# A change to a kernel

A Trainium2 kernel in Tile. Each change is traced through the code before it is run; then its result is given, and at the end why.

## The inputs

From the reference program:

~~~python
D_MODEL = 1024
BATCH = 1
SEQ = 512
DEPTH = 2
N_MIXERS = 2
N_A_LAYERS = (DEPTH + 1) // 2
N_B_LAYERS = DEPTH // 2
DIL_CONFIGS = ((128, 1), (512, 4), (2048, 16))
N_GROUPS = len(DIL_CONFIGS)
A_HEADS = 8
A_HEAD_DIM = 128
A_WIDTH = A_HEADS * A_HEAD_DIM
A_QKV_COLS = 3 * N_GROUPS * A_WIDTH
B_HEADS = 8
Q_LORA = 256
KV_LORA = 128
NOPE_DIM = 128
ROPE_DIM = 64
V_DIM = 128
QK_DIM = NOPE_DIM + ROPE_DIM
B_IN_COLS = Q_LORA + KV_LORA + ROPE_DIM
D_FF = 4 * D_MODEL
ROPE_THETA = 10000.0
EPS = 1e-6
Q_BLOCK = 128
NEG_FILL = -1e30
kernel_name = "hybrid_dilated_mla_encoder"
_drawn_inputs = setup_inputs
def setup_inputs(seed: int = 0) -> dict:
    key = jax.random.key(seed)
    ks = jax.random.split(key, 16)
    def w(k, shape, fan_in):
        return jax.random.normal(k, shape, jnp.float32) * (fan_in ** -0.5)
    def gain(k, shape):
        return 1.0 + 0.05 * jax.random.normal(k, shape, jnp.float32)
    return {
        "x": jax.random.normal(ks[0], (BATCH, SEQ, D_MODEL), jnp.float32),
        "norm_mix": gain(ks[1], (DEPTH, D_MODEL)),
        "norm_ffn": gain(ks[2], (DEPTH, D_MODEL)),
        "a_w_qkv": w(ks[3], (N_A_LAYERS, D_MODEL, A_QKV_COLS), D_MODEL),
        "a_q_gain": gain(ks[4], (N_A_LAYERS, N_GROUPS, A_HEAD_DIM)),
        "a_k_gain": gain(ks[5], (N_A_LAYERS, N_GROUPS, A_HEAD_DIM)),
        "a_w_o": w(ks[6], (N_A_LAYERS, A_WIDTH, D_MODEL), A_WIDTH),
        "b_w_in": w(ks[7], (N_B_LAYERS, D_MODEL, B_IN_COLS), D_MODEL),
        "b_q_a_gain": gain(ks[8], (N_B_LAYERS, Q_LORA)),
        "b_w_qb": w(ks[9], (N_B_LAYERS, Q_LORA, B_HEADS * QK_DIM), Q_LORA),
        "b_kv_a_gain": gain(ks[10], (N_B_LAYERS, KV_LORA)),
        "b_w_kvb": w(ks[11], (N_B_LAYERS, KV_LORA, B_HEADS * (NOPE_DIM + V_DIM)), KV_LORA),
        "b_q_gain": gain(ks[12], (N_B_LAYERS, QK_DIM)),
        "b_k_gain": gain(ks[13], (N_B_LAYERS, QK_DIM)),
        "b_w_o": w(ks[14], (N_B_LAYERS, B_HEADS * V_DIM, D_MODEL), B_HEADS * V_DIM),
        "ffn_w1": w(jax.random.fold_in(ks[15], 0), (DEPTH, D_MODEL, D_FF), D_MODEL),
        "ffn_w2": w(jax.random.fold_in(ks[15], 1), (DEPTH, D_FF, D_MODEL), D_FF),
    }
def setup_inputs(seed=0):
    import zlib
    import numpy as np
    out = dict(_drawn_inputs(seed))
    spreads = {}
    factors = {'norm_mix': 3.711,
     'a_q_gain': 8.0,
     'a_k_gain': 8.0,
     'b_q_a_gain': 8.0,
     'b_kv_a_gain': 4.39,
     'b_q_gain': 8.0,
     'b_k_gain': 8.0}
    for name, (base, spread) in spreads.items():
        noise = np.random.default_rng([zlib.crc32(name.encode()), seed]).standard_normal(out[name].shape)
        drawn = base * np.exp(spread * noise) if base else spread * noise
        out[name] = __import__('jax').numpy.asarray(drawn.astype(out[name].dtype))
    for name, factor in factors.items():
        out[name] = (out[name] * factor).astype(out[name].dtype)
    return out
~~~

## The kernel

This version passes the check below. Parts that the changes do not touch are left out, as marked.

~~~python
import math
from contextlib import ExitStack
import numpy as np
import concourse.bass as bass
import concourse.tile as tile
from concourse import mybir
from concourse._compat import with_exitstack
F32 = mybir.dt.float32
F32R = mybir.dt.float32r
AF = mybir.ActivationFunctionType
ALU = mybir.AluOpType
AX = mybir.AxisListType
PSUM = bass.MemoryType.PSUM
P = 128
S = 512
NT = S // P
D = 1024
KD = D // P
NG = 3
HA = 8
HB = 8
DH = 128
QL, KVL, RD = 256, 128, 64
QKD = DH + RD
# ... lines 25 to 29 left out
SCALE_B = 1.0 / math.sqrt(QKD)
# ... lines 31 to 35 left out
C_COSA = C_SINB + NT * 32
C_SINA = C_COSA + NT * 64
# ... lines 38 to 45 left out
C_KEEP = C_COSA
# ... lines 47 to 70 left out
def encoder_kernel(ctx: ExitStack, tc: tile.TileContext, x, norm_mix, norm_ffn, a_w_qkv, a_q_gain, a_k_gain,
# ... lines 72 to 74 left out
    V, A, G, PE = nc.vector, nc.scalar, nc.gpsimd, nc.tensor
    uid = [0]
    def nm(s):
        uid[0] += 1
        return f"{s}_{uid[0]}"
    x_v = x[0].rearrange("(m r) d -> m r d", r=NT)
    out_v = out[0].rearrange("(m r) d -> m r d", r=NT)
    cpool = ctx.enter_context(tc.tile_pool(name="cpool", bufs=1))
    big = ctx.enter_context(tc.tile_pool(name="big", bufs=1))
    wp = ctx.enter_context(tc.tile_pool(name="wp", bufs=4))
    gp = ctx.enter_context(tc.tile_pool(name="gp", bufs=1))
    st = ctx.enter_context(tc.tile_pool(name="st", bufs=6))
    acc_p = ctx.enter_context(tc.tile_pool(name="acc_p", bufs=4, space=PSUM))
# ... lines 88 to 94 stand in the diff
    def transpose(o, i):
        PE.transpose(o, i, ident)
    def rstd_of(ss, n, dim, name):
        v = st.tile([P, 8], F32, tag="rs_v", name=nm("rs_v"))
        G.tensor_scalar(v[:, :n], ss, 1.0 / dim, EPS, op0=ALU.mult, op1=ALU.add)
# ... lines 100 to 118 stand in the diff
        kt0 = 0
        for gi, g in enumerate(groups):
# ... lines 121 to 143 stand in the diff
            return [(ah, hi[:, :n], sl), (ah, lo[:, :n], sl), (al, hi[:, :n], sl)]
        return mm
# ... lines 146 to 154 stand in the diff
        for half in range(2):
            tp = tp_p.tile([P, 512], F32, tag="tp", name=nm("tp"))
            for j in range(4):
                transpose(tp[:, j * P:(j + 1) * P], xn[:, (half * 4 + j) * P:(half * 4 + j + 1) * P])
            hi = hT[:, half * 4:half * 4 + 4, 0, r * P:(r + 1) * P]
            lo = hT[:, half * 4:half * 4 + 4, 1, r * P:(r + 1) * P]
            tv = tp.rearrange("p (k t) -> p k t", k=4)
            A.activation(hi, tv, AF.Copy)
            V.tensor_tensor(lo, tv, hi.bitcast(F32), op=ALU.subtract)
    def gain_table(src, n, name):
        t = gp.tile([P, D], F32, tag="gain", name=nm(name))
        nc.sync.dma_start(t[:, :n], src.partition_broadcast(P))
        return t
    def new_hT():
# ... lines 169 to 182 stand in the diff
            tc.tile_pool(name="adram", bufs=2, space=bass.MemoryType.DRAM) as ad:
        ca = ap_.tile([P, C_ALL - C_KEEP], F32, name="ca")
        nc.sync.dma_start(ca, consts[:, C_KEEP:C_ALL])
        def cc(a, b):
            return ca[:, a - C_KEEP:b - C_KEEP]
        cosA = cc(C_COSA, C_SINA).rearrange("p (r d) -> p r d", r=NT)
        sinA = cc(C_SINA, C_M1).rearrange("p (r d) -> p r d", r=NT)
        m1, m2 = cc(C_M1, C_M2), cc(C_M2, C_M0)
        m0 = cc(C_M0, C_SEL).rearrange("p (i k) -> p i k", i=NT)
        sel, r4, sel2, i4 = cc(C_SEL, C_R4), cc(C_R4, C_SEL2), cc(C_SEL2, C_I4), cc(C_I4, C_ALL)
# ... lines 193 to 210 stand in the diff
                a4 = acc.rearrange("p (c d) -> p c d", c=4)
                a5 = acc.rearrange("p (t h d) -> p t h d", t=2, h=2)
                ss = st.tile([P, 8], F32, tag="qss", name=nm("qss"))
                junk = aw.tile([P, P], F32, tag="junk", name=nm("junk"), bufs=1)
                for c in range(4):
                    A.activation(junk, a4[:, c], AF.Square, accum_out=ss[:, c:c + 1])
                t1 = aw.tile([P, 4, DH], F32, tag="t1", name=nm("t1"))
                t2 = aw.tile([P, 4, DH], F32, tag="t2", name=nm("t2"))
                t15 = t1.rearrange("p (t h) d -> p t h d", t=2)
                t25 = t2.rearrange("p (t h) d -> p t h d", t=2)
                V.tensor_tensor(t15, a5, cosg[g][:, r].unsqueeze(2).broadcast_to([P, 2, 2, DH]), op=ALU.mult)
                for hf in range(2):
                    o_ = 64 - hf * 64
                    V.tensor_tensor(t25[:, :, :, hf * 64:hf * 64 + 64], a5[:, :, :, o_:o_ + 64],
                                    sing[g][:, r, :, o_:o_ + 64].unsqueeze(2).broadcast_to([P, 2, 2, 64]),
                                    op=ALU.mult)
                rs = rstd_of(ss[:, 0:4], 4, DH, "qrs")
                G.tensor_tensor(t1, t1, t2, op=ALU.add)
                G.tensor_tensor(t1, t1, rs.unsqueeze(2).broadcast_to([P, 4, DH]), op=ALU.mult)
                tp = tp_p.tile([P, 512], F32, tag="tp", name=nm("tp"))
                for c in range(4):
                    transpose(tp[:, c * P:(c + 1) * P], t1[:, c])
                tv = tp.rearrange("p (c t) -> p c t", c=4)
                if g == 0:
                    dst = qkT.rearrange("p c (m r) -> p c m r", r=NT)[:, :, :, r]
# ... lines 236 to 243 stand in the diff
                for part in range(2 if g == 0 else 1):
                    sc = sc_p.tile([P, 512], F32, tag="sc", name=nm("sc"))
                    pt = Pt[g][h]
                    if g == 0:
                        for ii in range(2):
                            i = 2 * part + ii
                            q_i = qT[:, i * P:(i + 1) * P]
                            PE.matmul(sc[:, ii * 256:ii * 256 + 128], lhsT=q_i, rhs=kT[:, i * P:(i + 1) * P],
                                      start=True, stop=True)
                            base, step = SEG_A[i], SEG_B[i] - SEG_A[i]
                            for s_, off in ((0, SEG_A[i]), (1, SEG_B[i])):
                                PE.matmul(sc[:, ii * 256 + 128 + 64 * s_:ii * 256 + 192 + 64 * s_], lhsT=q_i,
# ... lines 256 to 276 left out
            vt = aw.tile([P, NT, NG, DH], F32, tag="vt", name=nm("vt"))
            def evac(r, acc):
                A.activation(vt[:, r], acc[:, :384].rearrange("p (g d) -> p g d", g=NG), AF.Copy)
# ... lines 280 to 289 left out
            ps = sc_p.tile([P, 512], F32, tag="sc", name=nm("scm"))
# ... lines 291 to 295 left out
            mx = st.tile([P, 2, NT], F32, tag="mx", name=nm("mx"), bufs=2)
# ... lines 297 to 315 left out
            ps2 = sc_p.tile([P, 512], F32, tag="sc", name=nm("scm"))
# ... lines 317 to 324 left out
        def pv(b, h, Pt, vt, v0n, v0c):
            pts = []
            for g in (1, 2):
                tp = tp_p.tile([P, 512], F32, tag="tp", name=nm("tp"))
                for r in range(NT):
                    transpose(tp[:, r * P:(r + 1) * P], Pt[g][h][:, r])
                pT = aw.tile([P, 512], F32, tag="pT", name=nm("pT"), bufs=4)
# ... lines 332 to 334 left out
                tp = tp_p.tile([P, 512], F32, tag="tp", name=nm("tp"))
                for i in range(NT):
                    transpose(tp[:, i * P:(i + 1) * P], Pt[0][h][:, i, part * P:(part + 1) * P])
                pT = aw.tile([P, 512], F32, tag="pT", name=nm("pT"), bufs=4)
# ... lines 339 to 341 left out
            o = sc_p.tile([P, 512], F32, tag="sc", name=nm("sco"))
            ov = o.rearrange("p (r m) -> p r m", r=NT)
            for r in range(NT):
                for g in (1, 2):
                    PE.matmul(o[:, r * P:(r + 1) * P], lhsT=vt[:, r, g], rhs=pts[g - 1][:, r * P:(r + 1) * P],
                              start=(r == 0 and g == 1), stop=False, skip_group_check=True)
            for i in range(NT):
                for part, vv in ((0, v0n), (1, v0c)):
                    PE.matmul(ov[:, :, 32 * i:32 * i + 32], lhsT=vv[:, i, h], rhs=pts[2 + part][:, i * P:(i + 1) * P],
                              start=False, stop=(i == NT - 1 and part == 1), skip_group_check=True)
            V.tensor_copy(oT[:, 2 * b + h], o)
        for b in range(HA // 2):
# ... lines 354 to 361 stand in the diff
            v0c = ap_.tile([P, NT, 2, DH], F32, tag="v0c", name=nm("v0c"))
            nc.sync.dma_start(v0n, vd.rearrange("(i p) (h d) -> p i h d", p=P, h=2))
# ... lines 364 to 369 stand in the diff
    def project(oT_hl, w, resid, gain_src, hT_n, pool, g_name):
        gain = gain_table(gain_src, D, g_name)
        for c in range(2):
            def evac(r, acc, c=c):
                sl = resid[:, r, 512 * c:512 * c + 512]
                V.tensor_tensor(sl, sl, acc, op=ALU.add)
                if c == 1:
                    norm_tile(r, resid[:, r], gain, hT_n, pool)
            run_block(w_units(w, 512 * c, 512), [1, 1, 1, 1] if c == 0 else [4], 512, act_stationary(oT_hl, 512), evac)
    def mlp(w1, w2, hT_m, resid, pool, done):
        for half in range(2):
            a2 = pool.tile([P, 16, 2, S], F32R, tag="a2", name=nm("a2"))
# ... lines 382 to 401 stand in the diff
                    V.tensor_tensor(sl, sl, acc, op=ALU.add)
                    if half == 1 and c == 1:
                        done(r)
# ... lines 405 to 419 stand in the diff
        def done0(r):
# ... lines 421 to 428 stand in the diff
                tc.tile_pool(name="bw", bufs=2, reuse_waits="tile") as bw:
            cosB = ck[:, C_COSB:C_SINB].rearrange("p (r d) -> p r d", r=NT)
            sinB = ck[:, C_SINB:C_COSA].rearrange("p (r d) -> p r d", r=NT)
            gl = bp.tile([P, QL + KVL], F32, name="gl")
            nc.sync.dma_start(gl[:, 0:QL], b_q_a_gain[0].partition_broadcast(P))
            nc.sync.dma_start(gl[:, QL:QL + KVL], b_kv_a_gain[0].partition_broadcast(P))
            gr = bp.tile([P, 2, RD], F32, name="gr")
            gn = bp.tile([P, 2], F32, name="gn")
            for t, src in enumerate((b_q_gain, b_k_gain)):
                nc.sync.dma_start(gr[:, t], src[0, DH:QKD].partition_broadcast(P))
                nc.sync.dma_start(gn[:, t:t + 1], src[0, 0:DH].unsqueeze(1))
            cgB = bp.tile([P, NT, 2, RD], F32, name="cgB")
            sgB = bp.tile([P, NT, 2, RD], F32, name="sgB")
            for t in range(2):
                for hf in range(2):
                    gb = gr[:, t, hf * 32:hf * 32 + 32].unsqueeze(1).broadcast_to([P, NT, 32])
                    G.tensor_tensor(cgB[:, :, t, hf * 32:hf * 32 + 32], cosB, gb, op=ALU.mult)
                    G.tensor_tensor(sgB[:, :, t, hf * 32:hf * 32 + 32], sinB, gb, op=ALU.mult)
            G.tensor_scalar(sgB[:, :, :, 32:64], sgB[:, :, :, 32:64], -1.0, None, op0=ALU.mult)
            cT = bp.tile([P, 3, 2, S], F32R, name="cT")
            krr = bp.tile([P, NT, RD], F32, name="krr")
            ssr = bp.tile([P, NT], F32, name="ssr")
            def evac_lat(r, acc):
                junk = bw.tile([P, QL], F32, tag="junkb", name=nm("junkb"), bufs=1)
                ss = st.tile([P, 8], F32, tag="lss", name=nm("lss"))
                A.activation(junk, acc[:, 0:QL], AF.Square, accum_out=ss[:, 0:1])
                A.activation(junk[:, 0:KVL], acc[:, QL:QL + KVL], AF.Square, accum_out=ss[:, 1:2])
                A.activation(junk[:, 0:RD], acc[:, 384:448], AF.Square, accum_out=ssr[:, r:r + 1])
                v = st.tile([P, 8], F32, tag="rs_v", name=nm("rs_v"))
                G.tensor_scalar(v[:, 0:1], ss[:, 0:1], 1.0 / QL, EPS, op0=ALU.mult, op1=ALU.add)
                G.tensor_scalar(v[:, 1:2], ss[:, 1:2], 1.0 / KVL, EPS, op0=ALU.mult, op1=ALU.add)
                rs = st.tile([P, 8], F32, tag="lrs", name=nm("lrs"))
                G.tensor_tensor(rs[:, 0:2], v[:, 0:2], nhalf[:, 0:2], op=ALU.pow)
                cn = bw.tile([P, QL + KVL], F32, tag="cn", name=nm("cn"))
                V.scalar_tensor_tensor(cn[:, 0:QL], acc[:, 0:QL], rs[:, 0:1], gl[:, 0:QL], op0=ALU.mult, op1=ALU.mult)
                V.scalar_tensor_tensor(cn[:, QL:384], acc[:, QL:384], rs[:, 1:2], gl[:, QL:384], op0=ALU.mult,
                                       op1=ALU.mult)
                t2 = bw.tile([P, RD], F32, tag="kr2", name=nm("kr2"))
                V.tensor_tensor(krr[:, r], acc[:, 384:448], cgB[:, r, 1], op=ALU.mult)
                V.tensor_tensor(t2[:, 0:32], acc[:, 416:448], sgB[:, r, 1, 32:64], op=ALU.mult)
                V.tensor_tensor(t2[:, 32:64], acc[:, 384:416], sgB[:, r, 1, 0:32], op=ALU.mult)
                G.tensor_tensor(krr[:, r], krr[:, r], t2, op=ALU.add)
                tp = tp_p.tile([P, 512], F32, tag="tp", name=nm("tp"))
                for j in range(3):
                    transpose(tp[:, j * P:(j + 1) * P], cn[:, j * P:(j + 1) * P])
                tv = tp[:, :384].rearrange("p (k t) -> p k t", k=3)
# ... lines 475 to 578 stand in the diff
        with tc.tile_pool(name="bn", bufs=1, reuse_waits="tile") as bn:
            project(oB, b_w_o[0], resid, norm_ffn[1:2, :].rearrange("o d -> (o d)"), hT, bn, "g_ffn1")
    with tc.tile_pool(name="mlp1", bufs=1, reuse_waits="tile") as mp:
        mlp(ffn_w1[1], ffn_w2[1], hT, resid, mp, lambda r: nc.sync.dma_start(out_v[:, r, :], resid[:, r]))
_INS = ['x', 'norm_mix', 'norm_ffn', 'a_w_qkv', 'a_q_gain', 'a_k_gain', 'a_w_o', 'b_w_in', 'b_q_a_gain', 'b_w_qb',
        'b_kv_a_gain', 'b_w_kvb', 'b_q_gain', 'b_k_gain', 'b_w_o', 'ffn_w1', 'ffn_w2']
_OUTS = [((1, 512, 1024), 'float32')]
def kernel(**inputs):
    import numpy as _np
    import concourse.bacc as _bacc
    import concourse.tile as _tile
    from concourse import mybir as _mybir
    from concourse.bass_utils import run_bass_kernel_spmd as _run
    nc = _bacc.Bacc("TRN2", target_bir_lowering=False, num_devices=1)
    arrays, args = {}, []
    for name in _INS:
        a = _np.ascontiguousarray(inputs[name])
        arrays[f"in_{name}_dram"] = a
        args.append(nc.dram_tensor(f"in_{name}_dram", a.shape, _mybir.dt.from_np(a.dtype), kind="ExternalInput").ap())
    c = shape_constants()
    arrays["in_consts_dram"] = c
    args.append(nc.dram_tensor("in_consts_dram", c.shape, _mybir.dt.from_np(c.dtype), kind="ExternalInput").ap())
# ... lines 601 to 607 stand in the diff
    return got[0]
~~~

## The check

Each version is built for the chip and then run in the instruction-level simulator with its race detector on. The run must end, and the outputs must be finite and agree with the reference within bounds. A version can fail by a data race, a semaphore race, a deadlock, NaN or inf, wrong values, a read of memory that it has not written, or a refusal by the build. The simulator fills memory that was never written with NaN and refuses most reads of bytes that still belong to an earlier tile. Tile gives a tile its slot at its first write; tiles of one tag take their slots in the order in which the code first writes them, while other ready work may be reordered; a deadlock over slots is found when the kernel is built. The race detector takes semaphore waits and drains, with what follows from them, as order. Queue order serves between TensorE's matmuls and transposes, except in the row-tile case below; on another engine it does not order a compute instruction's write after an earlier compute instruction's read, whatever the distance. It also counts as data races, when nothing orders them, two engines on one PSUM bank and 32-partition quadrant, reads included; two matmuls from different row tiles of one tiling mode into one bank and quadrant; and two Pool instructions in which different Q7 cores both read or both write the same 16 partitions, the cores being counted from each operand's start partition. A wait on an engine's compute instruction covers its earlier compute instructions. Most reads of SBUF or PSUM bytes last written under another tensor's name are refused, padding included.

## Change 1, to the kernel above

~~~diff
--- before.py
+++ after.py
@@ -88,7 +88,6 @@
     tp_p = ctx.enter_context(tc.tile_pool(name="tp_p", bufs=2, space=PSUM))
     sc_p = ctx.enter_context(tc.tile_pool(name="sc_p", bufs=2, space=PSUM))
     ck = cpool.tile([P, C_KEEP], F32, name="ck")
-    nc.sync.dma_start(ck, consts[:, 0:C_KEEP])
     ident = ck[:, C_ID:C_ID + P]
     nhalf = cpool.tile([P, 8], F32, name="nhalf")
     V.memset(nhalf, -0.5)
@@ -100,19 +99,25 @@
         r = st.tile([P, 8], F32, tag=name, name=nm(name))
         G.tensor_tensor(r[:, :n], v[:, :n], nhalf[:, :n], op=ALU.pow)
         return r[:, :n]
-    def load_unit(src, nk, dims, n):
+    early = {}
+    def load_raw(src, nk, dims, n):
         raw = wp.tile([P, 2, 512], F32, tag="raw", name=nm("raw"), bufs=3)
-        hi = wp.tile([P, 2, 512], F32R, tag="whi", name=nm("whi"))
-        lo = wp.tile([P, 2, 512], F32R, tag="wlo", name=nm("wlo"))
         dst = raw[:, :nk, :n]
         if dims:
             dst = dst.rearrange("p k (t c) -> p k t c", t=dims)
-        for k in range(nk):
-            nc.sync.dma_start(dst[:, k], src[:, k])
+            for k in range(nk):
+                nc.sync.dma_start(dst[:, k], src[:, k])
+        else:
+            nc.sync.dma_start(dst, src)
+        return raw
+    def load_unit(src, nk, dims, n, key=None):
+        raw = early.pop(key) if key in early else load_raw(src, nk, dims, n)
+        hi = wp.tile([P, 2, 512], F32R, tag="whi", name=nm("whi"))
+        lo = wp.tile([P, 2, 512], F32R, tag="wlo", name=nm("wlo"))
         A.activation(hi[:, :nk, :n], raw[:, :nk, :n], AF.Copy)
         V.tensor_tensor(lo[:, :nk, :n], raw[:, :nk, :n], hi[:, :nk, :n].bitcast(F32), op=ALU.subtract)
         return hi, lo, nk
-    def run_block(units, groups, n, mm, evac, outs=NT):
+    def run_block(units, groups, n, mm, evac, outs=NT, name=None, halves=1):
         accs = [acc_p.tile([P, 512], F32, tag="acc", name=nm("acc")) for _ in range(outs)]
         total = sum(u[1] for u in units)
         ui = 0
@@ -121,23 +126,24 @@
             loaded = []
             for _ in range(g):
                 src, nk, dims = units[ui]
-                loaded.append(load_unit(src, nk, dims, n))
+                loaded.append(load_unit(src, nk, dims, n, (name, ui)))
                 ui += 1
             nkt = 0
-            for o in range(outs):
-                kt = kt0
-                for hi, lo, nk in loaded:
-                    for j in range(nk):
-                        for p_i, (lt, rt, oc) in enumerate(mm(o, kt, hi[:, j], lo[:, j])):
-                            PE.matmul(accs[o][:, oc], lhsT=lt, rhs=rt, start=(kt == 0 and p_i == 0),
-                                      stop=(kt == total - 1 and p_i % 3 == 2))
-                        kt += 1
-                nkt = kt
-                if gi == len(groups) - 1:
-                    evac(o, accs[o])
+            for hv in range(halves):
+                for o in range(outs):
+                    kt = kt0
+                    for hi, lo, nk in loaded:
+                        for j in range(nk):
+                            for p_i, (lt, rt, oc) in enumerate(mm(o, kt, hi[:, j], lo[:, j], hv)):
+                                PE.matmul(accs[o][:, oc], lhsT=lt, rhs=rt, start=(kt == 0 and p_i == 0 and hv == 0),
+                                          stop=(kt == total - 1 and p_i == 2), skip_group_check=halves > 1)
+                            kt += 1
+                    nkt = kt
+                    if gi == len(groups) - 1 and hv == halves - 1:
+                        evac(o, accs[o])
             kt0 = nkt
     def act_stationary(hT, n):
-        def mm(r, kt, hi, lo):
+        def mm(r, kt, hi, lo, hv):
             ah = hT[:, kt, 0, r * P:(r + 1) * P]
             al = hT[:, kt, 1, r * P:(r + 1) * P]
             sl = slice(0, n)
@@ -146,9 +152,9 @@
     def w_units(w, n0, n):
         v = w.rearrange("(k p) c -> p k c", p=P)
         return [(v[:, k:k + 2, n0:n0 + n], 2, None) for k in range(0, v.shape[1], 2)]
-    def norm_tile(r, src, gain_b, hT, pool):
+    def norm_tile(r, src, gain_b, hT, pool, xn_bufs=2):
         ss = st.tile([P, 8], F32, tag="nss", name=nm("nss"))
-        xn = pool.tile([P, D], F32, tag="xn", name=nm("xn"), bufs=2)
+        xn = pool.tile([P, D], F32, tag="xn", name=nm("xn"), bufs=xn_bufs)
         A.activation(xn, src, AF.Square, accum_out=ss[:, 0:1])
         rs = rstd_of(ss[:, 0:1], 1, D, "nrs")
         V.scalar_tensor_tensor(xn, src, rs, gain_b, op0=ALU.mult, op1=ALU.mult)
@@ -169,14 +175,28 @@
         return big.tile([P, KD, 2, S], F32R, tag="hT", name=nm("hT"))
     hT = new_hT()
     x16 = ctx.enter_context(tc.tile_pool(name="x16", bufs=1))
-    gain_b = gain_table(norm_mix[0:1, :].rearrange("o d -> (o d)"), D, "g_mix0")
-    with tc.tile_pool(name="n0", bufs=1, reuse_waits="tile") as n0:
-        for r in range(NT):
-            xt = n0.tile([P, D], F32, tag="xt", name=nm("xt"), bufs=4)
-            nc.sync.dma_start(xt, x_v[:, r, :])
-            norm_tile(r, xt, gain_b, hT, n0)
     w6 = a_w_qkv[0].rearrange("(k p) (t g h d) -> p k t g (h d)", p=P, t=3, g=NG, h=HA)
     w7 = a_w_qkv[0].rearrange("(k p) (t g h d) -> p k t g h d", p=P, t=3, g=NG, h=HA)
+    def qk_units(b, g):
+        return [(w6[:, k:k + 2, 0:2, g, 256 * b:256 * b + 256], 2, 2) for k in range(0, KD, 2)]
+    with tc.tile_pool(name="n0", bufs=1, reuse_waits="tile") as n0:
+        xts = [n0.tile([P, D], F32, tag="xt", name=nm("xt"), bufs=4) for r in range(NT)]
+        def load_x(r):
+            for hf in range(2):
+                nc.sync.dma_start(xts[r][:, 512 * hf:512 * hf + 512], x_v[:, r, 512 * hf:512 * hf + 512])
+        def load_w0(k):
+            early[("first", k)] = load_raw(*qk_units(0, 0)[k], 512)
+        load_x(0)
+        nc.sync.dma_start(ck, consts[:, 0:C_KEEP])
+        gain_b = gain_table(norm_mix[0:1, :].rearrange("o d -> (o d)"), D, "g_mix0")
+        load_w0(0)
+        load_x(1)
+        load_w0(1)
+        load_x(2)
+        load_x(3)
+        load_w0(2)
+        for r in range(NT):
+            norm_tile(r, xts[r], gain_b, hT, n0)
     oT = x16.tile([P, HA, S], F32, tag="x16", name="oT")
     with tc.tile_pool(name="apool", bufs=1, reuse_waits="tile") as ap_, \
             tc.tile_pool(name="aw", bufs=2, reuse_waits="tile") as aw, \
@@ -193,18 +213,17 @@
         gqk = ap_.tile([P, 2, NG * DH], F32, name="gqk")
         for t, src in enumerate((a_q_gain, a_k_gain)):
             nc.sync.dma_start(gqk[:, t, :], src[0].rearrange("g d -> (g d)").partition_broadcast(P))
-        cosg, sing = [], []
-        for g in range(NG):
+        cosg, sing = {}, {}
+        def tables(g):
             cg = ap_.tile([P, NT, 2, DH], F32, name=f"cosg{g}")
             sg = ap_.tile([P, NT, 2, DH], F32, name=f"sing{g}")
             for t in range(2):
                 for hf in range(2):
                     gb = gqk[:, t, g * DH + hf * 64:g * DH + hf * 64 + 64].unsqueeze(1).broadcast_to([P, NT, 64])
-                    G.tensor_tensor(cg[:, :, t, hf * 64:hf * 64 + 64], cosA, gb, op=ALU.mult)
-                    G.tensor_tensor(sg[:, :, t, hf * 64:hf * 64 + 64], sinA, gb, op=ALU.mult)
-            G.tensor_scalar(sg[:, :, :, 64:128], sg[:, :, :, 64:128], -1.0, None, op0=ALU.mult)
-            cosg.append(cg)
-            sing.append(sg)
+                    V.tensor_tensor(cg[:, :, t, hf * 64:hf * 64 + 64], cosA, gb, op=ALU.mult)
+                    V.scalar_tensor_tensor(sg[:, :, t, hf * 64:hf * 64 + 64], sinA, -1.0 if hf else 1.0, gb,
+                                           op0=ALU.mult, op1=ALU.mult)
+            cosg[g], sing[g] = cg, sg
         def qk_block(b, g, Pt, stats, first):
             qkT = aw.tile([P, 4, S], F32, tag="qkT", name=nm("qkT"))
             def evac(r, acc):
@@ -236,8 +255,8 @@
                 else:
                     dst = qkT[:, :, r * P:(r + 1) * P]
                 A.activation(dst, tv, AF.Copy)
-            units = [(w6[:, k:k + 2, 0:2, g, 256 * b:256 * b + 256], 2, 2) for k in range(0, KD, 2)]
-            run_block(units, [4] if first else [1] * 4, 512, act_stationary(hT, 512), evac)
+            run_block(qk_units(b, g), [4] if first else [1] * 4, 512, act_stationary(hT, 512), evac,
+                      name="first" if first else None)
             m, den, nb = stats
             for h in range(2):
                 qT, kT = qkT[:, h], qkT[:, 2 + h]
@@ -354,8 +373,14 @@
             Pt = [[ap_.tile([P, NT, 256 if g == 0 else P], F32, tag=f"P{g}{h}", name=nm("P")) for h in range(2)]
                   for g in range(NG)]
             stats = [st.tile([P, NG, 2, NT], F32, tag=f"stat{j}", name=nm("stat"), bufs=2) for j in range(3)]
-            for g in range(NG):
-                qk_block(b, g, Pt, stats, b == 0 and g == 0)
+            def qk_all():
+                for g in range(NG):
+                    if b == 0:
+                        tables(g)
+                    qk_block(b, g, Pt, stats, b == 0 and g == 0)
+            last = b == HA // 2 - 1
+            if not last:
+                qk_all()
             vd = ad.tile([S, 2 * DH], F32, tag="vd", name=nm("vd"))
             vts = [v_block(b, h, vd) for h in range(2)]
             v0n = ap_.tile([P, NT, 2, DH], F32, tag="v0n", name=nm("v0n"))
@@ -364,6 +389,9 @@
             for i in range(NT):
                 for s_, off in ((0, SEG_A[i]), (1, SEG_B[i])):
                     nc.sync.dma_start(v0c[64 * s_:64 * s_ + 64, i], vd[off:off + 64, :].rearrange("p (h d) -> p h d", h=2))
+            if last:
+                qk_all()
+                oA = new_hT()
             merge(stats, Pt)
             for h in range(2):
                 pv(b, h, Pt, vts[h], v0n, v0c)
@@ -382,20 +410,19 @@
             for grp in range(4):
                 c0 = (half * 4 + grp) * 512
                 first = half == 0 and grp == 0
-                def mm(o, kt, hi, lo, split=first):
+                def mm(o, kt, hi, lo, hv, n=256 if first else 512):
                     wh, wl = hi[:, o * P:(o + 1) * P], lo[:, o * P:(o + 1) * P]
-                    sl = slice(0, 512)
-                    hh, hl = hT_m[:, kt, 0, :], hT_m[:, kt, 1, :]
+                    sl = slice(hv * n, hv * n + n)
+                    hh, hl = hT_m[:, kt, 0, sl], hT_m[:, kt, 1, sl]
                     return [(wh, hh, sl), (wh, hl, sl), (wl, hh, sl)]
                 def evac(o, acc, grp=grp):
                     f = grp * 4 + o
-                    rl = pool.tile([P, S], F32, tag="rl", name=nm("rl"), bufs=3)
+                    rl = pool.tile([P, S], F32, tag="rl", name=nm("rl"), bufs=2)
                     A.activation(rl, acc, AF.Relu)
                     A.activation(a2[:, f, 0], rl, AF.Square)
-                    sq = pool.tile([P, S], F32, tag="sq", name=nm("sq"), bufs=2)
-                    V.tensor_tensor(sq, rl, rl, op=ALU.mult)
-                    V.tensor_tensor(a2[:, f, 1], sq, a2[:, f, 0].bitcast(F32), op=ALU.subtract)
-                run_block(w_units(w1, c0, 512), [1] * 4, 512, mm, evac)
+                    V.tensor_tensor(rl, rl, rl, op=ALU.mult)
+                    V.tensor_tensor(a2[:, f, 1], rl, a2[:, f, 0].bitcast(F32), op=ALU.subtract)
+                run_block(w_units(w1, c0, 512), [4] if first else [1] * 4, 512, mm, evac, halves=2 if first else 1)
             for c in range(2):
                 def evac(r, acc, c=c):
                     sl = resid[:, r, 512 * c:512 * c + 512]
@@ -405,15 +432,16 @@
                 run_block(w_units(w2[2048 * half:2048 * half + 2048, :], 512 * c, 512),
                           [1] * 4 + [4] if half == 1 and c == 1 else [1] * 8, 512, act_stationary(a2, 512), evac)
     resid = None
+    h1p = tc.tile_pool(name="h1p", bufs=1, reuse_waits="tile")
+    h1 = h1p.__enter__()
+    hT = h1.tile([P, KD, 2, S], F32R, name="hT_f0")
     with tc.tile_pool(name="mo", bufs=1, reuse_waits="tile") as mo:
-        oA = mo.tile([P, HA, 2, S], F32R, name="oA")
         for h in range(HA):
             A.activation(oA[:, h, 0], oT[:, h], AF.Copy)
             V.tensor_tensor(oA[:, h, 1], oT[:, h], oA[:, h, 0].bitcast(F32), op=ALU.subtract)
         resid = x16.tile([P, NT, D], F32, tag="x16", name="resid")
         for r in range(NT):
             nc.sync.dma_start(resid[:, r], x_v[:, r, :])
-        hT = new_hT()
         project(oA, a_w_o[0], resid, norm_ffn[0:1, :].rearrange("o d -> (o d)"), hT, mo, "g_ffn0")
     with tc.tile_pool(name="mlp0", bufs=1, reuse_waits="tile") as mp:
         state = {}
@@ -421,8 +449,9 @@
             if r == 0:
                 state["g"] = gain_table(norm_mix[1:2, :].rearrange("o d -> (o d)"), D, "g_mix1")
                 state["hT"] = new_hT()
-            norm_tile(r, resid[:, r], state["g"], state["hT"], mp)
+            norm_tile(r, resid[:, r], state["g"], state["hT"], mp, xn_bufs=1)
         mlp(ffn_w1[0], ffn_w2[0], hT, resid, mp, done0)
+    h1p.__exit__(None, None, None)
     hT = state["hT"]
     if True:
         with tc.tile_pool(name="bpool", bufs=1, reuse_waits="tile") as bp, \
@@ -475,104 +504,163 @@
                 hi, lo = cT[:, :, 0, r * P:(r + 1) * P], cT[:, :, 1, r * P:(r + 1) * P]
                 A.activation(hi, tv, AF.Copy)
                 V.tensor_tensor(lo, tv, hi.bitcast(F32), op=ALU.subtract)
-            run_block(w_units(b_w_in[0], 0, 448), [4], 448, act_stationary(hT, 448), evac_lat)
-            oB = new_hT()
-            for b in range(HB // 2):
-                qn = bw.tile([P, 2, 2, S], F32R, tag="qn", name=nm("qn"))
-                kn = bw.tile([P, 2, 2, S], F32R, tag="kn", name=nm("kn"))
-                qr = bw.tile([P, 2, S], F32R, tag="qr", name=nm("qr"))
-                kr = bw.tile([P, 2, 2, S], F32R, tag="kr", name=nm("kr"))
-                vt = bw.tile([P, NT, 2, DH], F32, tag="vb", name=nm("vb"))
-                rq = bw.tile([P, NT, 2], F32, tag="rqs", name=nm("rqs"))
-                def evac_q(r, acc):
-                    a3 = acc[:, :384].rearrange("p (h d) -> p h d", h=2)
-                    junk = bw.tile([P, QL], F32, tag="junkb", name=nm("junkb"), bufs=1)
-                    ss = st.tile([P, 8], F32, tag="qss", name=nm("qss"))
-                    for h in range(2):
-                        A.activation(junk[:, 0:QKD], a3[:, h], AF.Square, accum_out=ss[:, h:h + 1])
-                    rs = rstd_of(ss[:, 0:2], 2, QKD, "qrs")
-                    G.tensor_scalar(rq[:, r], rs, SCALE_B, None, op0=ALU.mult)
-                    qs = bw.tile([P, 2, DH], F32, tag="qs", name=nm("qs"), bufs=1)
-                    A.activation(qs, a3[:, :, 0:DH], AF.Copy)
-                    rt = bw.tile([P, 2, RD], F32, tag="rt", name=nm("rt"), bufs=1)
-                    r2 = bw.tile([P, 2, RD], F32, tag="r2", name=nm("r2"), bufs=1)
-                    V.tensor_tensor(rt, a3[:, :, DH:QKD], cgB[:, r, 0].unsqueeze(1).broadcast_to([P, 2, RD]), op=ALU.mult)
-                    for hf in range(2):
-                        o_ = 32 - 32 * hf
-                        V.tensor_tensor(r2[:, :, hf * 32:hf * 32 + 32], a3[:, :, DH + o_:DH + o_ + 32],
-                                        sgB[:, r, 0, o_:o_ + 32].unsqueeze(1).broadcast_to([P, 2, 32]), op=ALU.mult)
-                    rd = bw.tile([P, 2, 2, RD], F32, tag="rd", name=nm("rd"), bufs=1)
-                    G.tensor_tensor(rd[:, :, 0], rt, r2, op=ALU.add)
-                    G.tensor_copy(rd[:, :, 1], rd[:, :, 0])
+            wq = b_w_qb[0].rearrange("(k p) c -> p k c", p=P)
+            wkv = b_w_kvb[0].rearrange("(k p) c -> p k c", p=P)
+            def new_pair(p):
+                d = {"p": p}
+                d["qn"] = [bw.tile([P, 2, 2, P], F32R, tag=f"qn{r}", name=nm("qn")) for r in range(NT)]
+                d["qr"] = [bw.tile([P, 2, P], F32R, tag=f"qr{r}", name=nm("qr")) for r in range(NT)]
+                d["kn"] = bw.tile([P, 2, 2, S], F32R, tag="kn", name=nm("kn"), bufs=2)
+                d["kr"] = bw.tile([P, 2, 2, S], F32R, tag="kr", name=nm("kr"), bufs=2)
+                d["v"] = bw.tile([P, NT, 2, DH], F32, tag="vb", name=nm("vb"), bufs=2)
+                d["rq"] = bw.tile([P, NT, 2], F32, tag="rqs", name=nm("rqs"), bufs=2)
+                d["wq"] = load_unit(wq[:, :, 384 * p:384 * p + 384], 2, None, 384)
+                d["wkv"] = load_unit(wkv[:, :, 512 * p:512 * p + 512], 1, None, 512)
+                return d
+            def proj(d, which, r, k0, n):
+                hi, lo, nk = d[which]
+                acc = acc_p.tile([P, 512], F32, tag="acc", name=nm("acc"))
+                sl = slice(r * P, (r + 1) * P)
+                for j in range(nk):
+                    for i, (c, w) in enumerate(((0, hi), (0, lo), (1, hi))):
+                        PE.matmul(acc[:, :n], lhsT=cT[:, k0 + j, c, sl], rhs=w[:, j, :n], start=(j == 0 and i == 0),
+                                  stop=(j == nk - 1 and i == 2))
+                return acc
+            def q_chunk(d, r):
+                acc = proj(d, "wq", r, 0, 384)
+                a3 = acc[:, :384].rearrange("p (h d) -> p h d", h=2)
+                junk = bw.tile([P, QL], F32, tag="junkb", name=nm("junkb"), bufs=1)
+                ss = st.tile([P, 8], F32, tag="qss", name=nm("qss"))
+                for h in range(2):
+                    A.activation(junk[:, 0:QKD], a3[:, h], AF.Square, accum_out=ss[:, h:h + 1])
+                rs = rstd_of(ss[:, 0:2], 2, QKD, "qrs")
+                G.tensor_scalar(d["rq"][:, r], rs, SCALE_B, None, op0=ALU.mult)
+                qs = bw.tile([P, 2, DH], F32, tag="qs", name=nm("qs"), bufs=2)
+                A.activation(qs, a3[:, :, 0:DH], AF.Copy)
+                rt = bw.tile([P, 2, RD], F32, tag="rt", name=nm("rt"))
+                r2 = bw.tile([P, 2, RD], F32, tag="r2", name=nm("r2"))
+                V.tensor_tensor(rt, a3[:, :, DH:QKD], cgB[:, r, 0].unsqueeze(1).broadcast_to([P, 2, RD]), op=ALU.mult)
+                for hf in range(2):
+                    o_ = 32 - 32 * hf
+                    V.tensor_tensor(r2[:, :, hf * 32:hf * 32 + 32], a3[:, :, DH + o_:DH + o_ + 32],
+                                    sgB[:, r, 0, o_:o_ + 32].unsqueeze(1).broadcast_to([P, 2, 32]), op=ALU.mult)
+                rd = bw.tile([P, 2, 2, RD], F32, tag="rd", name=nm("rd"), bufs=2)
+                G.tensor_tensor(rd[:, :, 0], rt, r2, op=ALU.add)
+                G.tensor_copy(rd[:, :, 1], rd[:, :, 0])
+                def part2():
                     tp = tp_p.tile([P, 512], F32, tag="tp", name=nm("tp"))
                     for h in range(2):
                         transpose(tp[:, h * P:(h + 1) * P], qs[:, h])
                         transpose(tp[:, (2 + h) * P:(3 + h) * P], rd[:, h].rearrange("p c d -> p (c d)"))
                     tv = tp.rearrange("p (c t) -> p c t", c=4)
-                    sl = slice(r * P, (r + 1) * P)
-                    A.activation(qn[:, :, 0, sl], tv[:, 0:2], AF.Copy, scale=gn[:, 0:1])
-                    V.scalar_tensor_tensor(qn[:, :, 1, sl], tv[:, 0:2], gn[:, 0:1], qn[:, :, 0, sl].bitcast(F32),
+                    qn, qr = d["qn"][r], d["qr"][r]
+                    A.activation(qn[:, :, 0], tv[:, 0:2], AF.Copy, scale=gn[:, 0:1])
+                    V.scalar_tensor_tensor(qn[:, :, 1], tv[:, 0:2], gn[:, 0:1], qn[:, :, 0].bitcast(F32),
                                            op0=ALU.mult, op1=ALU.subtract)
-                    A.activation(qr[:, :, sl], tv[:, 2:4], AF.Copy)
-                    V.tensor_tensor(qr[64:128, :, sl], tv[64:128, 2:4], qr[64:128, :, sl].bitcast(F32), op=ALU.subtract)
-                def evac_kv(r, acc):
-                    a4 = acc.rearrange("p (h c d) -> p h c d", h=2, c=2)
-                    junk = bw.tile([P, QL], F32, tag="junkb", name=nm("junkb"), bufs=1)
-                    ss = st.tile([P, 8], F32, tag="kss", name=nm("kss"))
-                    for h in range(2):
-                        A.activation(junk[:, 0:DH], a4[:, h, 0], AF.Square, accum_out=ss[:, h:h + 1])
-                    G.tensor_tensor(ss[:, 0:2], ss[:, 0:2], ssr[:, r:r + 1].broadcast_to([P, 2]), op=ALU.add)
-                    rs = rstd_of(ss[:, 0:2], 2, QKD, "krs")
-                    A.activation(vt[:, r], a4[:, :, 1], AF.Copy)
-                    ks = bw.tile([P, 2, DH], F32, tag="ks", name=nm("ks"), bufs=1)
-                    V.tensor_tensor(ks, a4[:, :, 0], rs.unsqueeze(2).broadcast_to([P, 2, DH]), op=ALU.mult)
-                    kd = bw.tile([P, 2, 2, RD], F32, tag="kd", name=nm("kd"), bufs=1)
-                    for h in range(2):
-                        G.tensor_scalar(kd[:, h], krr[:, r].unsqueeze(1).broadcast_to([P, 2, RD]), rs[:, h:h + 1], None,
-                                        op0=ALU.mult)
+                    A.activation(qr, tv[:, 2:4], AF.Copy)
+                    V.tensor_tensor(qr[64:128], tv[64:128, 2:4], qr[64:128].bitcast(F32), op=ALU.subtract)
+                return part2
+            def kv_chunk(d, r):
+                acc = proj(d, "wkv", r, 2, 512)
+                a4 = acc.rearrange("p (h c d) -> p h c d", h=2, c=2)
+                junk = bw.tile([P, QL], F32, tag="junkb", name=nm("junkb"), bufs=1)
+                ss = st.tile([P, 8], F32, tag="kss", name=nm("kss"))
+                for h in range(2):
+                    A.activation(junk[:, 0:DH], a4[:, h, 0], AF.Square, accum_out=ss[:, h:h + 1])
+                G.tensor_tensor(ss[:, 0:2], ss[:, 0:2], ssr[:, r:r + 1].broadcast_to([P, 2]), op=ALU.add)
+                rs = rstd_of(ss[:, 0:2], 2, QKD, "krs")
+                A.activation(d["v"][:, r], a4[:, :, 1], AF.Copy)
+                ks = bw.tile([P, 2, DH], F32, tag="ks", name=nm("ks"), bufs=2)
+                V.tensor_tensor(ks, a4[:, :, 0], rs.unsqueeze(2).broadcast_to([P, 2, DH]), op=ALU.mult)
+                kd = bw.tile([P, 2, 2, RD], F32, tag="kd", name=nm("kd"), bufs=2)
+                for h in range(2):
+                    G.tensor_scalar(kd[:, h], krr[:, r].unsqueeze(1).broadcast_to([P, 2, RD]), rs[:, h:h + 1], None,
+                                    op0=ALU.mult)
+                def part2():
                     tp = tp_p.tile([P, 512], F32, tag="tp", name=nm("tp"))
                     for h in range(2):
                         transpose(tp[:, h * P:(h + 1) * P], ks[:, h])
                         transpose(tp[:, (2 + h) * P:(3 + h) * P], kd[:, h].rearrange("p c d -> p (c d)"))
                     tv = tp.rearrange("p (c t) -> p c t", c=4)
                     sl = slice(r * P, (r + 1) * P)
+                    kn, kr = d["kn"], d["kr"]
                     A.activation(kn[:, :, 0, sl], tv[:, 0:2], AF.Copy, scale=gn[:, 1:2])
                     V.scalar_tensor_tensor(kn[:, :, 1, sl], tv[:, 0:2], gn[:, 1:2], kn[:, :, 0, sl].bitcast(F32),
                                            op0=ALU.mult, op1=ALU.subtract)
                     A.activation(kr[:, :, 0, sl], tv[:, 2:4], AF.Copy)
                     V.tensor_tensor(kr[:, :, 1, sl], tv[:, 2:4], kr[:, :, 0, sl].bitcast(F32), op=ALU.subtract)
-                wq = b_w_qb[0].rearrange("(k p) c -> p k c", p=P)
-                wkv = b_w_kvb[0].rearrange("(k p) c -> p k c", p=P)
-                cq, ckv = cT[:, 0:2], cT[:, 2:3]
-                run_block([(wq[:, :, 384 * b:384 * b + 384], 2, None)], [1], 384, act_stationary(cq, 384), evac_q)
-                run_block([(wkv[:, :, 512 * b:512 * b + 512], 1, None)], [1], 512, act_stationary(ckv, 512), evac_kv)
-                for h in range(2):
-                    pT = [bw.tile([P, S], F32, tag=f"pT{j}", name=nm("pT"), bufs=1) for j in range(NT)]
-                    for r in range(NT):
-                        sl = slice(r * P, (r + 1) * P)
-                        sc = sc_p.tile([P, 512], F32, tag="sc", name=nm("sc"))
-                        ops = [(qn[:, h, 0, sl], kn[:, h, 0]), (qn[:, h, 0, sl], kn[:, h, 1]),
-                               (qn[:, h, 1, sl], kn[:, h, 0]), (qr[:, h, sl], kr[:, h, 0]), (qr[:, h, sl], kr[:, h, 1])]
-                        for i, (lt, rt) in enumerate(ops):
-                            PE.matmul(sc, lhsT=lt, rhs=rt, start=(i == 0), stop=(i == 4))
-                        mx = st.tile([P, 4], F32, tag="bmx", name=nm("bmx"))
-                        V.tensor_reduce(mx[:, 0:1], sc, axis=AX.X, op=ALU.max)
-                        V.tensor_scalar(mx[:, 1:2], mx[:, 0:1], rq[:, r, h:h + 1], -1.0, op0=ALU.mult, op1=ALU.mult)
-                        pe = bw.tile([P, S], F32, tag="pe", name=nm("pe"), bufs=3)
-                        A.activation(pe, sc, AF.Exp, bias=mx[:, 1:2], scale=rq[:, r, h:h + 1], accum_out=mx[:, 2:3])
-                        V.reciprocal(mx[:, 3:4], mx[:, 2:3])
-                        G.tensor_scalar(pe, pe, mx[:, 3:4], None, op0=ALU.mult)
-                        tp = tp_p.tile([P, 512], F32, tag="tp", name=nm("tp"))
-                        for j in range(NT):
-                            transpose(tp[:, j * P:(j + 1) * P], pe[:, j * P:(j + 1) * P])
-                        for j in range(NT):
-                            eng = V.tensor_copy if j % 2 else A.copy
-                            eng(pT[j][:, sl], tp[:, j * P:(j + 1) * P])
-                    o = sc_p.tile([P, 512], F32, tag="sc", name=nm("sco"))
+                return part2
+            def score(d, h, r):
+                qn, qr, kn, kr = d["qn"][r], d["qr"][r], d["kn"], d["kr"]
+                rq = d["rq"][:, r, h:h + 1]
+                sc = sc_p.tile([P, 512], F32, tag="sc", name=nm("sc"))
+                ops = [(qn[:, h, 0], kn[:, h, 0]), (qn[:, h, 0], kn[:, h, 1]), (qn[:, h, 1], kn[:, h, 0]),
+                       (qr[:, h], kr[:, h, 0]), (qr[:, h], kr[:, h, 1])]
+                for i, (lt, rt) in enumerate(ops):
+                    PE.matmul(sc, lhsT=lt, rhs=rt, start=(i == 0), stop=(i == 4))
+                mx = st.tile([P, 4], F32, tag="bmx", name=nm("bmx"))
+                V.tensor_reduce(mx[:, 0:1], sc, axis=AX.X, op=ALU.max)
+                V.tensor_scalar(mx[:, 1:2], mx[:, 0:1], rq, -1.0, op0=ALU.mult, op1=ALU.mult)
+                pe = bw.tile([P, S], F32, tag="pe", name=nm("pe"), bufs=3)
+                A.activation(pe, sc, AF.Exp, bias=mx[:, 1:2], scale=rq, accum_out=mx[:, 2:3])
+                V.reciprocal(mx[:, 3:4], mx[:, 2:3])
+                G.tensor_scalar(pe, pe, mx[:, 3:4], None, op0=ALU.mult)
+                def part2(pT):
+                    tp = tp_p.tile([P, 512], F32, tag="tp", name=nm("tp"))
                     for j in range(NT):
-                        PE.matmul(o, lhsT=vt[:, j, h], rhs=pT[j], start=(j == 0), stop=(j == NT - 1))
-                    A.activation(oB[:, 2 * b + h, 0], o, AF.Copy)
-                    V.tensor_tensor(oB[:, 2 * b + h, 1], o, oB[:, 2 * b + h, 0].bitcast(F32), op=ALU.subtract)
+                        transpose(tp[:, j * P:(j + 1) * P], pe[:, j * P:(j + 1) * P])
+                    tv = tp.rearrange("p (j t) -> p j t", j=NT)
+                    dst = pT[:, :, r * P:(r + 1) * P]
+                    if r % 2:
+                        A.activation(dst, tv, AF.Copy)
+                    else:
+                        V.tensor_copy(dst, tv)
+                return part2
+            def pv_b(d, h, pT):
+                o = acc_p.tile([P, 512], F32, tag="acc", name=nm("acco"))
+                for j in range(NT):
+                    PE.matmul(o, lhsT=d["v"][:, j, h], rhs=pT[:, j], start=(j == 0), stop=(j == NT - 1))
+                hh = 2 * d["p"] + h
+                A.activation(oB[:, hh, 0], o, AF.Copy)
+                V.tensor_tensor(oB[:, hh, 1], o, oB[:, hh, 0].bitcast(F32), op=ALU.subtract)
+            late = []
+            def evac_lat2(r, acc):
+                evac_lat(r, acc)
+                if r == 0:
+                    late.append(new_pair(0))
+                late.append(kv_chunk(late[0], r))
+                late.append(q_chunk(late[0], r))
+                if len(late) > 3:
+                    late.pop(1)()
+                    late.pop(1)()
+            run_block(w_units(b_w_in[0], 0, 448), [4], 448, act_stationary(hT, 448), evac_lat2)
+            oB = new_hT()
+            cur = late.pop(0)
+            for f in late:
+                f()
+            pend, tail, nxt = [], [], None
+            for s_ in range(HB * NT + 2):
+                p, h, r = s_ // 8, s_ // 4 % 2, s_ % 4
+                if s_ < HB * NT:
+                    if h == 0 and r == 0 and p:
+                        cur = nxt
+                    if h == 0 and r == 0 and p + 1 < HB // 2:
+                        nxt = new_pair(p + 1)
+                    pend.append((cur, h, r, score(cur, h, r)))
+                    if p + 1 < HB // 2:
+                        tail.append((kv_chunk, q_chunk)[h](nxt, r))
+                if len(tail) > 1 or (tail and r == 3 and h == 1):
+                    tail.pop(0)()
+                    if r == 3 and h == 1:
+                        while tail:
+                            tail.pop(0)()
+                if s_ >= 2:
+                    d, h2, r2, f = pend.pop(0)
+                    if r2 == 0:
+                        pT = bw.tile([P, NT, S], F32, tag="pT", name=nm("pT"))
+                    f(pT)
+                    if r2 == 3:
+                        pv_b(d, h2, pT)
     bh = ctx.enter_context(tc.tile_pool(name="bh", bufs=1, reuse_waits="tile"))
     hT = bh.tile([P, KD, 2, S], F32R, name="hT_f1")
     if True:
@@ -601,7 +689,7 @@
     for i, (shape, dtype) in enumerate(_OUTS):
         dt = _mybir.dt.from_np(_np.dtype(dtype))
         args.append(nc.dram_tensor(f"out_{i}_dram", shape, dt, kind="ExternalOutput").ap())
-    with _tile.TileContext(nc) as tc:
+    with _tile.TileContext(nc, schedule_with_timeline_sim=True) as tc:
         encoder_kernel(tc, *args)
     r = _run(nc, [arrays], core_ids=[0])
     got = tuple(r.results[0][f"out_{i}_dram"] for i in range(len(_OUTS)))
~~~

### Trace

**Step 1. Hunks.**
- The `ck` load moves to after `load_x(0)`.
- `load_unit` splits into `load_raw` plus the `early` dictionary. `run_block` gains `name` and `halves`, and `mm` gains `hv`.
- `norm_tile` gains `xn_bufs`.
- The x and first weight loads are hoisted.
- The cos/sin tables move to VectorE and are built per `g`.
- In the last `b`, `v_block` runs before `qk_all`. `oA` now comes from pool `big`, and the layer-0 FFN `hT` from the new pool `h1p`.
- In the mlp, `rl` gets 2 buffers, `sq` goes, and the first block runs in two halves.
- The B layer becomes a software pipeline: per-row `qn{r}` and `qr{r}`, a whole `pT`, double `qs`/`rd`/`ks`/`kd`, and `new_pair` called from `evac_lat2`.
- `schedule_with_timeline_sim=True` is added.

**Step 2. Early loads.** `load_w0(0..2)` write three `raw` tiles, which fill tag `raw` (`bufs=3`). The first `run_block`, with `name="first"`, pops keys 0, 1 and 2. Unit 3 calls `load_raw`, whose slot frees after unit 0's conversion, earlier in code order. Other callers have key `(None, ui)` or, in `new_pair`, `None`; neither is ever in `early`. `ck` is written before the first transpose reads `ident`. This closes.

**Step 3. Tables.** `V.scalar_tensor_tensor(sg..., sinA, -1.0 if hf else 1.0, gb, ...)` gives `-sinA*gb` in columns 64:128, as the removed Pool negation did. The operands are SBUF, [P, 4, 64]. `tables(g)` runs at `b == 0`, before `qk_block` reads `cosg[g]`. Closed.

**Step 4. Two halves in one bank.** Are columns 256:512 correct with no `start`? For o=0, hv=0, kt=0, p_i=0, `start` is true. The Trainium skill's PSUM page says such a matmul clears the written bits of the whole 2 KiB bank on its quadrants. With hv=1 the first write to columns 256:512 finds clear bits and overwrites, and later ones add. With groups `[4]`, the 4 units give 8 k tiles, all inside one pass of the outer loop, and `evac` runs only at hv=1. The values hold.

**Step 5. Last `b` and `oA`.** The final reads of `hT` are inside `qk_all`. `oA` takes the single `big` slot at its first write, in the `mo` block, after those reads. Its shape [P, 8, 2, 512] equals HA=8. `h1p` closes after `mo` and `mlp0`, in nesting order. No fault.

**Step 6. Does `mlp0` fit?** Resident pools in bytes per partition:
- `big`: 32768.
- `wp`: raw 3×4096, whi 4×4096, wlo 4×4096, which is 45056.
- `gp`: 4096.
- `x16`: 16384.

These sum to 98304. `ck` is printed only by names; `C_KEEP` covers at least ident (128 floats) and the cosB and sinB tables (128 each), about 1536 bytes, and `nhalf` adds 32. The nine printed eight-float tags of `st` take 1728, and the statistics around 800 more. `h1` adds 32768, `a2` 65536, `rl` 4096 and `xn` 4096. The sum is near 208900. The skill's SBUF page gives about 208 KiB usable, 212992 bytes. It fits by about 4 KB. With the old `rl`, `sq` and `xn` buffering it would have been about 219100, above that line.

**Step 7. Does the B layer fit?** The pool is opened with `tc.tile_pool(name="bw", bufs=2, ...)`, so each tag without its own `bufs` has two slots.
- `qn0..3`: 2048×2×4 = 16384.
- `qr0..3`: 1024×2×4 = 8192.
- `kn`: 8192×2 = 16384.
- `kr`: 16384.
- `vb`: 4096×2 = 8192.
- `pT` [P, 4, 512]: 8192×2 = 16384.
- `pe`: 2048×3 = 6144.
- `qs`, `rd`, `ks`, `kd`: 2048 each, 8192.
- `rt`, `r2`: 1024 each, 2048.
- `cn` 3072, `junkb` 1024, `kr2` 512, `rqs` 64.

`bw` totals 102976. `bpool` has `gl` 1536, `gr` 512, `gn` about 32, `cgB` and `sgB` 4096, `cT` 12288, `krr` 1024 and `ssr` about 32: 19520.

98304 + 19520 + 102976 = 220800 before `ck`, `nhalf` and `st`. That alone is 7808 bytes above 212992, and with the small pools about 12 KB above.

Is the same count consistent with the passing kernel? There `pT0..3` were single slots (8192 in all), `qs`, `rd`, `ks` and `kd` were 1024 each, `rt` and `r2` 512 each. That is 13312 less: 207488 plus about 4 KB of small pools, which lands just under 212992. So the count agrees with the passing code, and the change adds 13312 bytes where roughly 1 KB was free. Nothing in the diff shrinks a resident pool, and `h1p` is already closed here. The B pools do not fit.

**Step 8. Slots of `whi` in `evac_lat2`.** `run_block(w_units(b_w_in[0], 0, 448), [4], ...)` loads 4 units, so all four `whi` slots and all four `wlo` slots are live until the o=3 matmuls. After o=0, `evac_lat2(0)` calls `new_pair(0)`, whose `load_unit` needs a fifth and a sixth `whi`. These wait for the o=3 matmuls. `kv_chunk(late[0], 0)` writes an `acc` tile from `wkv`, and in code order that first write precedes the first write of `accs[1]`. Tiles of one tag are first written in code order. So `accs[1]` waits for the kv accumulator, which waits for `wkv`, which waits for a `whi` slot, which waits for the matmuls of o=1 to 3. This is a cycle on every schedule, a second and independent fault.

**Step 9. Remaining pipeline.** `late` after r=0 holds the pair and two closures; after r=1 it has five entries and pops two. In the main loop, at s_=2 `pend` yields r2=0 and allocates `pT`; at s_=33 it yields the last r2=3. At s_=7, 15 and 23 `tail` empties before `cur = nxt`. `rq`, `kn`, `kr` and `v` have two slots for two live pairs. These indices are sound. `qr[64:128]` has both inputs starting at partition 64, so the quadrants agree.

**Step 10. Weighing.** Two faults look certain: the SBUF overflow of `bpool` plus `bw`, and the slot cycle between `whi` and `acc`. Both would appear while the kernel is built. The overflow follows from the declared tiles and buffer counts alone, while the cycle needs the scheduler to walk the instructions, so the space refusal should be met first. The printed text does not fix that order, so a deadlock is the runner-up. The forecast is a refused build for lack of SBUF space.

Verdict before the run: the build refuses it (chance of passing: 4 in 100).

### Result

The version was refused by the build.

~~~text
ValueError: Not enough space for pool "bw" with 100.5625 kb per partition, max_allocated=0 in MemoryType.SB. There was 88.375 kb per partition left
  Pool allocated at kernel.py:458
  line 693, in kernel: encoder_kernel(tc, *args)
~~~

## Trying a fix

Step 7 found the overflow: its 102976 bytes for `bw` are the message's 100.5625 kb, against 88.375 kb left, so 12480 bytes must go. Step 8's slot cycle between `whi` and `acc` was not reached and is mended too. Single `qn{r}`/`qr{r}` slots suffice, since `score` reads a row before its successor is written.

~~~diff
--- before.py
+++ after.py
@@ -509,6 +509,6 @@
             def new_pair(p):
                 d = {"p": p}
-                d["qn"] = [bw.tile([P, 2, 2, P], F32R, tag=f"qn{r}", name=nm("qn")) for r in range(NT)]
-                d["qr"] = [bw.tile([P, 2, P], F32R, tag=f"qr{r}", name=nm("qr")) for r in range(NT)]
+                d["qn"] = [bw.tile([P, 2, 2, P], F32R, tag=f"qn{r}", name=nm("qn"), bufs=1) for r in range(NT)]
+                d["qr"] = [bw.tile([P, 2, P], F32R, tag=f"qr{r}", name=nm("qr"), bufs=1) for r in range(NT)]
                 d["kn"] = bw.tile([P, 2, 2, S], F32R, tag="kn", name=nm("kn"), bufs=2)
                 d["kr"] = bw.tile([P, 2, 2, S], F32R, tag="kr", name=nm("kr"), bufs=2)
@@ -538,6 +538,6 @@
                 qs = bw.tile([P, 2, DH], F32, tag="qs", name=nm("qs"), bufs=2)
                 A.activation(qs, a3[:, :, 0:DH], AF.Copy)
-                rt = bw.tile([P, 2, RD], F32, tag="rt", name=nm("rt"))
-                r2 = bw.tile([P, 2, RD], F32, tag="r2", name=nm("r2"))
+                rt = bw.tile([P, 2, RD], F32, tag="rt", name=nm("rt"), bufs=1)
+                r2 = bw.tile([P, 2, RD], F32, tag="r2", name=nm("r2"), bufs=1)
                 V.tensor_tensor(rt, a3[:, :, DH:QKD], cgB[:, r, 0].unsqueeze(1).broadcast_to([P, 2, RD]), op=ALU.mult)
                 for hf in range(2):
@@ -634,5 +634,5 @@
                     late.pop(1)()
                     late.pop(1)()
-            run_block(w_units(b_w_in[0], 0, 448), [4], 448, act_stationary(hT, 448), evac_lat2)
+            run_block(w_units(b_w_in[0], 0, 448), [1] * 4, 448, act_stationary(hT, 448), evac_lat2)
             oB = new_hT()
             cur = late.pop(0)
~~~

Single slots save 12288 bytes in `qn` and `qr` and 1024 in `rt` and `r2`, leaving 87.5625 kb for `bw`. With `[1] * 4`, all four `accs` are written before any evacuation, and three units' `whi` slots are free for `new_pair(0)`. The main risk is the pipeline's `vb`: its third tile waits for a `pv_b` that stands later in the code, which looks acyclic with three `acc` tiles live. Chance of passing: 77 in 100.

The patched version deadlocked.

~~~text
DeadlockException: Deadlock detected!
Tile whi_1796_9693 (needed by I-9695, InstActivation from kernel.py::117) is waiting for a slot of tag 'whi' of pool 'wp' (bufs=4); all of that tag's slots are held by whi_1512_8615, whi_1515_8621, whi_1638_9059, whi_1641_9065.
Tile raw_1804_9781 (needed by I-9782, InstDMACopy from kernel.py::111) is waiting for a slot of tag 'raw' of pool 'wp' (bufs=3); all of that tag's slots are held by raw_1795_9691, raw_1798_9721, raw_1801_9751.
Tile vb_1509_8611 (needed by I-8651, InstActivation from kernel.py::572) is waiting for a slot of tag 'vb' of pool 'bw' (bufs=2); all of that tag's slots are held by vb_1274_7819, vb_1386_8186.
Tile sc_1566_8812 (needed by I-8813, InstMatmult from kernel.py::600) is waiting for a slot of tag 'sc' of pool 'sc_p' (bufs=2); all of that tag's slots are held by sc_1541_8717, sc_1554_8765.
[cut]
~~~

### A second try, on top of the first

The run shows the space fault gone and another, which it hid, now visible. `vb_1274`, `vb_1386` and `vb_1509` belong to pairs 0, 1 and 2. At s_=8 `kv_chunk` first writes pair 2's `vb`, while pair 0's is read until `pv_b` at s_=9. The write of `d["v"]` and the later one of `ks` read one `acc` bank from two engines, so `ks` follows it. Part 2 at s_=9 transposes that `ks` into a `tp` ahead of the `tp` that finishes the `pT` of `pv_b`. That closes the cycle; step 9 missed it. The message is cut. Three `vb` slots are needed, 4096 bytes more, with only 832 free. A single `pT` frees 8192, and its next first write already follows the previous `pv_b` in the code.

~~~diff
--- before.py
+++ after.py
@@ -513,5 +513,5 @@
                 d["kn"] = bw.tile([P, 2, 2, S], F32R, tag="kn", name=nm("kn"), bufs=2)
                 d["kr"] = bw.tile([P, 2, 2, S], F32R, tag="kr", name=nm("kr"), bufs=2)
-                d["v"] = bw.tile([P, NT, 2, DH], F32, tag="vb", name=nm("vb"), bufs=2)
+                d["v"] = bw.tile([P, NT, 2, DH], F32, tag="vb", name=nm("vb"), bufs=3)
                 d["rq"] = bw.tile([P, NT, 2], F32, tag="rqs", name=nm("rqs"), bufs=2)
                 d["wq"] = load_unit(wq[:, :, 384 * p:384 * p + 384], 2, None, 384)
@@ -658,5 +658,5 @@
                     d, h2, r2, f = pend.pop(0)
                     if r2 == 0:
-                        pT = bw.tile([P, NT, S], F32, tag="pT", name=nm("pT"))
+                        pT = bw.tile([P, NT, S], F32, tag="pT", name=nm("pT"), bufs=1)
                     f(pT)
                     if r2 == 3:
~~~

With three `vb` slots, pair p+1 needs no slot whose last read stands later in the code. `bw` falls to 83.5625 kb, below 88.375. The single `pT` adds only a wait on an earlier `pv_b`. `kn`, `kr`, `qn` and `qr` are rewritten after the last score that reads them, and three `pe` slots cover the two-step delay. A remaining risk is a race or a wrong value that the deadlock kept from being reached. Chance of passing: 82 in 100.

The patched version passed the check.

The run confirms the patch, which cures both faults, in the check only: no chip ran it. `[1] * 4` was not tested alone. Given up are the grouped latent load and second slots of `qn{r}`, `qr{r}`, `pT`, `rt` and `r2`. The first try's "looks acyclic" was false. "Three `vb` slots are needed" is too strong: calling `kv_chunk` for a new pair's row 0 only after the earlier `pv_b` is another place to mend.

## Why change 1 failed

Two rules decide the case. First, a pool is reserved whole, so its tile sizes times their slots must fit what the resident pools leave, as the refusal shows; the figure of 208 KiB usable is the Trainium skill's SBUF page. Before the change `bw` asked 89664 bytes, which fits the same space, because `pT0` to `pT3`, `qs`, `rd`, `ks`, `kd`, `rt` and `r2` had one slot each.

Second, a tag needs as many slots as it has tiles live at one point in code order, unless the earlier last read can run before the waiting first write. Tile orders two engines on one PSUM bank within a tensor, reads included, so a blocked evacuation also holds the next engine's read of that accumulator. Before the change no pair was projected while the previous pair's scores and products were still pending, so two `vb` slots were enough.

On a chip. The build refuses this version, so no program exists and nothing reaches a chip.

The trace in hindsight. The forecast was right: the version was refused for lack of space in `bw`. Step 7 decided it, and its 13312 bytes of growth recount.

Step 9's entries and pops of `late`, `pend` and `tail` recount, but its "two live pairs" is false for `v`, and with it the statement that the indices are sound. The first patched version deadlocked there.

Step 6's small-pool sizes and step 7's "about 4 KB" rested on left-out lines; the message settles the space left.

Step 8's slot cycle was never run alone, since the pool is refused first and the first try changed the group `[4]` together with the slots. The patched version passes with that group split, which does not prove the cycle.

To carry over. When tiles become whole or double-buffered in a pool with a default `bufs=2`, multiply every tag by its slots and compare the pool's total with what the resident pools leave; when a loop is pipelined, count for each tag the tiles live in code order, up to the last delayed read, and where they outnumber the slots, check that the waiting first write does not hold up the read that frees its slot.
